# A change to a kernel

A Trainium2 kernel in raw Bass. Each change is traced through the code before it is run; then its result is given, and at the end why.

## The inputs

From the reference program:

~~~python
D_MODEL = 1024
BATCH = 1
SEQ = 512
DEPTH = 1
DEC_BATCH = 1
DEC_SEQ = 64
PAST_LEN = 128
CHUNK = 64
D_MIX = D_MODEL
POOL_WIDTH = D_MIX // 2
POOL_WINDOWS = (2, 4, 8, 16)
POOL_GROUPS = len(POOL_WINDOWS)
POOL_GROUP = POOL_WIDTH // POOL_GROUPS
POOL_HIST = max(POOL_WINDOWS) - 1
GLA_HEADS = 4
GLA_DV = (D_MIX - POOL_WIDTH) // GLA_HEADS
GLA_DK = GLA_DV // 2
GATE_RANK = 16
GATE_NORMALIZER = 16.0
N_IN = POOL_WIDTH + 2 * GLA_HEADS * GLA_DK + 2 * GLA_HEADS * GLA_DV + GATE_RANK
SPLITS = (POOL_WIDTH,
          POOL_WIDTH + GLA_HEADS * GLA_DK,
          POOL_WIDTH + 2 * GLA_HEADS * GLA_DK,
          POOL_WIDTH + 2 * GLA_HEADS * GLA_DK + GLA_HEADS * GLA_DV,
          POOL_WIDTH + 2 * GLA_HEADS * GLA_DK + 2 * GLA_HEADS * GLA_DV)
NUM_EXPERTS = 32
TOP_K = 4
EXPERT_FF = D_MODEL
SWIGLU_LIMIT = 7.0
SWIGLU_ALPHA = 1.702
MOE_BLOCK = 128
LN_EPS = 1e-5
RMS_EPS = 1e-6
kernel_name = "hybrid_pool_gla_moe_stream_step"
_drawn_inputs = setup_inputs
def setup_inputs(seed: int = 0) -> dict:
    key = jax.random.key(seed)
    ks = jax.random.split(key, 24)
    beta = (8.0 * DEPTH) ** -0.25
    nrm = lambda kk, shape, s: jax.random.normal(kk, shape, jnp.float32) * s
    return {
        "x_prompt": nrm(ks[0], (BATCH, SEQ, D_MODEL), 1.0),
        "x_sample": nrm(ks[1], (DEC_BATCH, DEC_SEQ, D_MODEL), 1.0),
        "state_pool": nrm(ks[2], (DEPTH, DEC_BATCH, POOL_HIST, POOL_WIDTH), 1.0),
        "state_gla": nrm(ks[3], (DEPTH, DEC_BATCH, GLA_HEADS, GLA_DK, GLA_DV), 1.0),
        "w_in": nrm(ks[4], (DEPTH, D_MODEL, N_IN), D_MODEL ** -0.5),
        "w_pool": nrm(ks[5], (DEPTH, POOL_GROUPS, POOL_GROUP, POOL_GROUP), POOL_GROUP ** -0.5),
        "pool_scale": 1.0 + nrm(ks[6], (DEPTH, POOL_WIDTH), 0.02),
        "w_gate_up": nrm(ks[7], (DEPTH, GATE_RANK, GLA_HEADS * GLA_DK), GATE_RANK ** -0.5),
        "b_gate": nrm(ks[8], (DEPTH, GLA_HEADS * GLA_DK), 0.01),
        "gla_norm_w": 1.0 + nrm(ks[9], (DEPTH, GLA_DV), 0.02),
        "w_out": nrm(ks[10], (DEPTH, D_MIX, D_MODEL), beta * D_MIX ** -0.5),
        "ln1_g": 1.0 + nrm(ks[11], (DEPTH, D_MODEL), 0.02),
        "ln1_b": nrm(ks[12], (DEPTH, D_MODEL), 0.01),
        "w_router": nrm(ks[13], (DEPTH, D_MODEL, NUM_EXPERTS), D_MODEL ** -0.5),
        "b_router": nrm(ks[14], (DEPTH, NUM_EXPERTS), 0.01),
        "w_gu": nrm(ks[15], (DEPTH, NUM_EXPERTS, D_MODEL, 2 * EXPERT_FF), D_MODEL ** -0.5),
        "b_gu": nrm(ks[16], (DEPTH, NUM_EXPERTS, 2 * EXPERT_FF), 0.01),
        "w_down": nrm(ks[17], (DEPTH, NUM_EXPERTS, EXPERT_FF, D_MODEL), beta * EXPERT_FF ** -0.5),
        "b_down": nrm(ks[18], (DEPTH, NUM_EXPERTS, D_MODEL), 0.01),
        "ln2_g": 1.0 + nrm(ks[19], (DEPTH, D_MODEL), 0.02),
        "ln2_b": nrm(ks[20], (DEPTH, D_MODEL), 0.01),
    }
def setup_inputs(seed=0):
    import zlib
    import numpy as np
    out = dict(_drawn_inputs(seed))
    spreads = {}
    factors = {'pool_scale': 2.768,
     'b_gate': 7.911,
     'b_router': 2.938,
     'b_gu': 8.0,
     'b_down': 8.0,
     'ln2_g': 2.834,
     'ln2_b': 5.898}
    for name, (base, spread) in spreads.items():
        noise = np.random.default_rng([zlib.crc32(name.encode()), seed]).standard_normal(out[name].shape)
        drawn = base * np.exp(spread * noise) if base else spread * noise
        out[name] = __import__('jax').numpy.asarray(drawn.astype(out[name].dtype))
    for name, factor in factors.items():
        out[name] = (out[name] * factor).astype(out[name].dtype)
    return out
~~~

## The kernel

This version passes the check below. Parts that the changes do not touch are left out, as marked.

~~~python
import concourse.bass as bass
from concourse import mybir
from contextlib import ExitStack
F32 = mybir.dt.float32
I32 = mybir.dt.int32
U32 = mybir.dt.uint32
F16 = mybir.dt.float16
ALU = mybir.AluOpType
ACT = mybir.ActivationFunctionType
AX = mybir.AxisListType
P = 128
D = 1024
KT = D // P
PROMPT, SAMPLE = 512, 64
TOK = PROMPT + SAMPLE
TILES = 5
ROWS = [P, P, P, P, SAMPLE]
RUN = 5
SHORT = 3
PLACES = PROMPT + SHORT + SAMPLE + 1
HOLD = PLACES // RUN
SPAN = P * RUN
CHUNK = 64
NCH = TOK // CHUNK
# ... lines 25 to 30 left out
E = 32
TOPK = 4
FF = 1024
BLK = 96
MAXB = -(-TOK // BLK)
# ... lines 36 to 39 left out
LN_EPS, RMS_EPS = 1e-5, 1e-6
GATE_NORM = 16.0
LIMIT, SWISH = 7.0, 1.702
W_UP, X_UP = 1024.0, 256.0
ROW_BUFS = 4
BUFS = 8
DOWN = 1.0 / (W_UP * X_UP)
CLAMP = 80.0 * GATE_NORM
def build(nc, x_prompt, x_sample, state_pool, state_gla, w_in, w_pool, pool_scale, w_gate_up,
          b_gate, gla_norm_w, w_out, ln1_g, ln1_b, w_router, b_router, w_gu, b_gu, w_down,
          b_down, ln2_g, ln2_b, y_prompt, y_sample, pool_prompt, gla_prompt, pool_sample,
          gla_sample):
    with ExitStack() as ctx:
# ... lines 53 to 59 stand in the diff
                        wide[1][:, 512:1024]]
        h_dram = nc.dram_tensor("h_rows", (SPAN, D), F32, kind="Internal").ap()
        part_dram = nc.dram_tensor("part_rows", (TOPK * SPAN, D), F32, kind="Internal").ap()
        def slot(s, a, b):
            return ring[:, s * SLOT:(s + 1) * SLOT].rearrange("p (a b) -> p a b", a=a)
        cursor = [0]
        def take(n, at=None):
# ... lines 67 to 73 stand in the diff
        tri = take(P)
        iota1 = take(P)
        iota_e = take(E)
        wr_sb = take(KT * E).rearrange("p (k e) -> p k e", e=E)
        br_sb = take(E)
# ... lines 79 to 85 stand in the diff
        n_over = take(2)
        n_over_i = take(2).bitcast(I32)
        small = take(96)
        A = cursor[0]
        xh, xl = [take(KT * TOK // 2).bitcast(F16).rearrange("p (k t) -> p k t", k=KT) for _ in range(2)]
        ext = take(GROUPS * EXTW).rearrange("p (g t) -> p g t", g=GROUPS)
        qk_at = cursor[0]
        qk = take(4 * TOK).rearrange("p (m t) -> p m t", m=4)
        dec_at = cursor[0]
        G = take(2 * TOK).rearrange("p (m t) -> p m t", m=2)
        B = take(2 * TOK).rearrange("p (m t) -> p m t", m=2)
        X = take(2 * TOK).rearrange("p (m t) -> p m t", m=2)
        zeros = work[:, 19887:19887 + 512]
        r = take(TILES * 512).rearrange("p (t e) -> p t e", t=TILES)
        wglr = take(KT * RANK).rearrange("p (k r) -> p k r", k=KT)
        glr_hl = [take(KT * RANK // 2).bitcast(F16).rearrange("p (k r) -> p k r", k=KT) for _ in range(2)]
# ... lines 102 to 109 left out
        xn = ring[:, 6 * SLOT:6 * SLOT + TILES * D].rearrange("p (t d) -> p t d", t=TILES)
        o_nat = ring[:, 6 * SLOT + 5120:6 * SLOT + 7680].rearrange("p (t e) -> p t e", t=TILES)
        tail7 = 6 * SLOT + 5120
        glrT = ring[0:RANK, tail7:tail7 + TOK]
        wgu16 = ring[0:RANK, tail7 + TOK:tail7 + TOK + 256]
        aux = ring[0:7, tail7 + 1920:tail7 + 1920 + P]
        hist = ring[0:HIST, tail7 + 832:tail7 + 832 + 512]
        keep = ring[:, tail7 + 1344:tail7 + 1344 + TOK]
# ... lines 118 to 129 left out
        bguT = take((E + 1) * 16, A + PLACES).rearrange("p (e f) -> p e f", f=16)
        pick, pick_g = [take(TOPK * E, dec_at + 3456 + i * TOPK * E).rearrange("p (k e) -> p k e", k=TOPK)
                        for i in range(2)]
        hT = [take(KT * P, A + 2304 + i * KT * P).rearrange("p (k t) -> p k t", k=KT)
              for i in range(2)]
        oT = take(4 * TOK, qk_at).rearrange("p (m t) -> p m t", m=4)
        sig = take(TILES * 512, dec_at).rearrange("p (t e) -> p t e", t=TILES)
        lng = take(D, dec_at)
        lnb = take(D, dec_at + D)
        cursor[0] = A + 2304
        g1 = take(4 * BLK).rearrange("p (c s) -> p c s", c=4)
        u1 = take(4 * BLK).rearrange("p (c s) -> p c s", c=4)
        sg = take(4 * BLK).rearrange("p (c s) -> p c s", c=4)
# ... lines 143 to 156 stand in the diff
            return work[:, at:at + n // 2].bitcast(F16)
        end_tok = [small[0:BLK, 92 + i:93 + i] for i in range(2)]
        y31_hi = half_at(A, D)
# ... lines 160 to 174 stand in the diff
        whi, wlo = split_w[:BUFS], split_w[BUFS:]
        orow_at = cursor[0]
        bd = work[BLK:P, orow_at:orow_at + D]
        orow = take(D)[0:BLK, :]
        cur = take(2)
        cur_i = take(2).bitcast(I32)
        before = take(E * (MAXB - 1))
# ... lines 182 to 187 stand in the diff
        yt = run(2 * D)
        part = [run(2 * D + RUN * D * (j + 1)) for j in range(TOPK - 1)]
        assert 2 * D + 2 * RUN * D <= 3 * SLOT and 2 * D + 4 * RUN * D <= 6 * SLOT
        part.append(work[:, dec_at:dec_at + RUN * D].rearrange("p (t d) -> p t d", t=RUN))
        assert dec_at + RUN * D <= orow_at
        x_in = [sem(f"x_in{t}") for t in range(TILES)]
        small_in, later_in = sem("small_in"), sem("later_in")
        slot_in = [sem(f"slot_in{s}") for s in range(RING)]
        split_done, down_read = sem("split_done"), sem("down_read")
        made = sem("made")
        xT_filled, xT_hi, xT_out = sem("xT_filled"), sem("xT_hi"), sem("xT_out")
        win_hi, win_lo = sem("win_hi"), sem("win_lo")
        glr_hi, glr_lo = sem("glr_hi"), sem("glr_lo")
# ... lines 201 to 223 left out
        routed, ranked = sem("routed"), sem("ranked")
        pos_ready = sem("pos_ready")
        gatesT_ready, gatesT_out, gatesT_zero = sem("gatesT_ready"), sem("gatesT_out"), sem("gatesT_zero")
        bd_in = sem("bd_in")
        h_in, part_in = sem("h_in"), [sem(f"part_in{j}") for j in range(TOPK)]
        zeroed, tok_known = sem("zeroed"), sem("tok_known")
        end_tok_known, end_hot_made = sem("end_tok_known"), sem("end_hot_made")
        bd_hi, bd_split = sem("bd_hi"), sem("bd_split")
        y30_high, y31_high, last_weighed = sem("y30_high"), sem("y31_high"), sem("last_weighed")
        gates_hi, gates_lo = sem("gates_hi"), sem("gates_lo")
        last_ready, sum_ready, sum_sent = sem("last_ready"), sem("sum_ready"), sem("sum_sent")
        square_done = sem("square_done")
        cnt_done = sem("cnt_done")
# ... lines 237 to 242 stand in the diff
        gate_free, gate_min = sem("gate_free"), sem("gate_min")
        up_free, up_clip, sig_done, gate_up = sem("up_free"), sem("up_clip"), sem("sig_done"), sem("gate_up")
        hm_done, out_ready = sem("hm_done"), sem("out_ready")
        scattered = sem("scattered")
        passed = sem("passed")
        ov_setup, ov_known, ov_pick = sem("ov_setup"), sem("ov_known"), sem("ov_pick")
        ov_place = sem("ov_place")
        acc_out, ln2_in = sem("acc_out"), sem("ln2_in")
        y_done, y_stored = sem("y_done"), sem("y_stored")
        N_SMALL, N_LATER = 6, 4
        MADE = 9 + GROUPS + 2
        PIECES = [("qk", 512, 4, 2), ("v", 1024, 5, 3), ("u", 0, 0, 4), ("r", 1536, 1, 5)]
        KINDS = [piece[0] for piece in PIECES]
        def parts(p):
            at = PIECES[p][3] * SLOT
            return [ring[:, at + i * SLOT // 2:at + (i + 1) * SLOT // 2].bitcast(F16)
                    .rearrange("p (k n) -> p k n", k=KT) for i in range(2)]
# ... lines 260 to 286 left out
            def step(ins):
                ins.then_inc(s, 1)
                n[0] += 1
                eng.wait_ge(s, n[0])
            return step
        block = ctx.enter_context(nc.Block())
# ... lines 293 to 295 left out
        def packed(s, u):
            at = s * SLOT + (u % 4) * KT * P
            return ring[:, at:at + KT * P].rearrange("p (k n) -> p k n", k=KT)
# ... lines 299 to 307 left out
        def _(sp):
# ... lines 309 to 323 left out
            assert len(loads) == N_SMALL + N_LATER
            for p, (_, c, s, _) in enumerate(PIECES):
# ... lines 326 to 339 left out
            def load(e, i, s):
                src = w_gu[bass.ds(e, 1), i] if i < 4 else w_down[bass.ds(e, 1), i - 4]
# ... lines 342 to 392 left out
        def _(pool):
            step = in_order(pool, pool_order)
            step(pool.memset(ident, 0.0))
            pool.affine_select(out=ident, in_=ident, compare_op=ALU.not_equal, fill=1.0, base=0,
# ... lines 397 to 402 left out
            pool.iota(iota1, pattern=[[1, P]], base=1, channel_multiplier=0,
# ... lines 404 to 416 left out
            for g in range(GROUPS):
                pool.tensor_scalar(rcnt[:, g, :], iota1[:, 0:16], float(2 << g), None, ALU.min)\
# ... lines 419 to 430 left out
            for g in range(GROUPS):
                u = ext[:, g, :]
                src, dst, other = u, pool_a, pool_b
                for k in range(g + 1):
                    d = 1 << k
                    lo = 2 * d - 1
                    step(pool.tensor_tensor(dst[:, lo:], src[:, lo:], src[:, lo - d:EXTW - d], ALU.add))
# ... lines 438 to 461 left out
            step(pool.memset(xg, 0.0))
# ... lines 463 to 467 left out
            def gather(m, q, q2):
                pool.wait_ge(rows_known, m + 1)
                if not isinstance(m, int):
# ... lines 471 to 473 left out
                pool.indirect_dma_start(xg, None, h_dram,
                                        bass.IndirectOffsetOnAxis(ap=tok_i[q], axis=0),
                                        bounds_check=PLACES - 1, oob_is_err=False)\
                    .then_inc(gathered[q2], 16)
            def scatter(n, p):
                if isinstance(n, int):
                    pool.wait_ge(dst_known, n + 1)
                    pool.wait_ge(out_ready, n + 2)
                else:
                    hold(pool, dst_known, n + 1)
                    hold(pool, out_ready, n + 1)
                pool.indirect_dma_start(part_dram, bass.IndirectOffsetOnAxis(ap=dst_i[p], axis=0),
# ... lines 486 to 489 left out
            for n in range(E):
                if n + 2 < E:
                    gather(n + 2, (n + 2) % ROW_BUFS, n % 2)
                if n == 1:
                    pool.iota(tok_row, pattern=[[1, RUN], [RUN, HOLD]], base=0, channel_multiplier=0,
                              allow_small_or_imprecise_dtypes=True).then_inc(tok_known, 1)
                if n + 2 < E:
                    scatter(n, n % ROW_BUFS)
# ... lines 498 to 505 left out
            for t in range(RUN):
                n = HOLD
                pool.wait_ge(square_done, t + 1)
                step(pool.tensor_scalar(small[0:n, 48 + t:49 + t], small[0:n, 48 + t:49 + t], LN_EPS / ALPHA ** 2,
                                        None, ALU.add))
# ... lines 511 to 513 left out
        def _(act):
# ... lines 515 to 547 left out
            def split_hi(j):
# ... lines 549 to 553 left out
                act.activation(parts(p)[0][:, :, b * P:(b + 1) * P], src[:, :, b * P:(b + 1) * P], ACT.Copy,
                               scale=W_UP).then_inc(win_hi, 1)
# ... lines 556 to 564 left out
            for i in range(END["gk"]):
                if i == 4:
                    act.wait_ge(small_in, 16 * N_SMALL)
                    act.activation(glr_hl[0], wglr, ACT.Copy, scale=W_UP).then_inc(glr_hi, 1)
# ... lines 569 to 641 left out
            def rows_hi(m, q):
                for b in range(2):
                    act.wait_ge(gT_ready, m * 2 + (b + 1))
                    act.activation(xhi[q][:, 4 * b:4 * b + 4, :], bank[b][:, 0:4 * BLK]
                                   .rearrange("p (k s) -> p k s", k=4), ACT.Copy, scale=X_UP).then_inc(gT_hi, 1)
            def hi(n, u, s, got):
# ... lines 648 to 650 left out
                act.activation(whi[u % BUFS], packed(s, u), ACT.Copy, scale=W_UP).then_inc(hi_done, 1)
# ... lines 652 to 655 left out
            def weigh(n, p):
                act.wait_ge(down_read, down_done(n))
                if not isinstance(n, int):
# ... lines 659 to 661 left out
                act.activation(orow, wide[1 if isinstance(n, int) else 0][0:BLK, :], ACT.Copy, scale=slots[p][:, 5:6])\
# ... lines 663 to 666 left out
            for n in range(E):
# ... lines 668 to 680 left out
                if n + 2 < E:
                    weigh(n, n % ROW_BUFS)
                elif n + 1 < E:
                    act.wait_ge(down_read, down_done(n))
                    act.activation(y30_hi[0:BLK, :], wide[1][0:BLK, :], ACT.Copy, scale=slots[n % ROW_BUFS][:, 5:6])\
# ... lines 686 to 688 left out
            act.activation(gatesT[:, 0:PROMPT], bank[0][0:E, :], ACT.Copy).then_inc(gatesT_out, 1)
            act.activation(gatesT[:, PROMPT + SHORT:PROMPT + SHORT + SAMPLE], bank[1][0:E, 0:SAMPLE], ACT.Copy)\
               .then_inc(gatesT_out, 1)
            act.wait_ge(gatesT_out, 2)
            act.activation(hot30[BLK:P, :].rearrange("e (t p) -> e t p", t=RUN),
                           gatesT.rearrange("e (p t) -> e t p", t=RUN), ACT.Copy).then_inc(gates_hi, 1)
            act.wait_ge(down_read, down_done(E - 1))
            act.activation(y31_hi[0:BLK, :], wide[1][0:BLK, :], ACT.Copy, scale=slots[(E - 1) % ROW_BUFS][:, 5:6])\
# ... lines 697 to 708 left out
            for t in range(RUN):
                n = HOLD
                act.wait_ge(sum_ready, t + 1)
                act.activation(part[0][0:n, t, :], yt[0:n, t, :], ACT.Square, scale=D ** -0.5,
                               bias=small[0:n, 40 + t:41 + t], accum_out=small[0:n, 48 + t:49 + t]).then_inc(square_done, 1)
        @block.tensor
        def _(pe):
            def mm(out, w, x, start, stop):
                return pe.matmul(out, w, x, start=start, stop=stop, skip_group_check=True)
            pe.wait_ge(made, 1)
            for t in range(TILES):
                n = ROWS[t]
                pe.wait_ge(x_in[t], 16)
                for b in range(2):
# ... lines 723 to 725 left out
                    for k in range(4):
                        last = pe.transpose(banks[b][:, k * P:k * P + n],
                                            xn[0:n, t, (4 * b + k) * P:(4 * b + k + 1) * P], ident[0:n, 0:n])
                    last.then_inc(xT_filled, 1)
            pe.wait_ge(xT_out, 10)
            def unit_out(i):
# ... lines 732 to 743 left out
                if kind == "gk":
                    pe.wait_ge(proj_out, END["glr"])
                    last = mm(pb[:, 0:n], wgu16[:, m * P:(m + 1) * P], glrT[:, a:a + n], True, True)
                wh, wl = glr_hl if kind == "glr" else parts(KINDS.index(kind)) if kind != "gk" else (None, None)
                xs = slice(a, a + n)
                for k in range(KT if kind != "gk" else 0):
                    if kind in ("v", "r"):
                        mm(pb[0:n, :], xh[:, k, xs], wh[:, k, :], k == 0, False)
                        mm(pb[0:n, :], xh[:, k, xs], wl[:, k, :], False, False)
                        last = mm(pb[0:n, :], xl[:, k, xs], wh[:, k, :], False, k == KT - 1)
                    else:
                        o = pb[0:RANK, 0:n] if kind == "glr" else pb[:, 0:n]
                        c = slice(0, RANK) if kind == "glr" else slice(m * P, (m + 1) * P)
                        mm(o, wh[:, k, c], xh[:, k, xs], k == 0, False)
                        mm(o, wh[:, k, c], xl[:, k, xs], False, False)
                        last = mm(o, wl[:, k, c], xh[:, k, xs], False, k == KT - 1)
                last.then_inc(proj_ready, 1)
            for i in range(END["v"]):
                if i == END["qk"]:
                    pe.wait_ge(small_in, 16 * N_SMALL)
                    for g in range(GROUPS):
                        pe.transpose(banks[0][:, g * P:g * P + HIST], hist[:, g * P:(g + 1) * P],
                                     ident[0:HIST, 0:HIST])
                    pe.transpose(banks[0][:, 32:39], aux, ident[0:7, 0:7]).then_inc(xT_filled, 1)
# ... lines 768 to 771 left out
            def kbl_tokens(f):
                if f >= 2:
                    pe.wait_ge(kbl_out, f - 1)
                for c in range(2 * f, min(2 * f + 2, NCH)):
                    for m in range(2):
                        last = pe.transpose(banks[f % 2][0:CHUNK, (c % 2) * 256 + m * P:(c % 2) * 256 + (m + 1) * P],
                                            kblT[:, m, c * CHUNK:(c + 1) * CHUNK], ident)
                last.then_inc(kbl_T, 1)
            def scores(f):
                if f >= 2:
                    pe.wait_ge(att_out, f - 1)
                for c in range(2 * f, min(2 * f + 2, NCH)):
                    for h in range(HEADS):
                        o = (c % 2) * 256 + h * CHUNK
                        last = mm(banks[2 + f % 2][0:CHUNK, o:o + CHUNK],
                                  kd[:, h, c * CHUNK:(c + 1) * CHUNK], qd[:, c, h, :], True, True)
                last.then_inc(att_ready, 1)
            def history():
                pe.wait_ge(proj_out, END["u"])
                pe.wait_ge(att_out, 5)
                for st, c0 in enumerate((SEG_S - HIST, EXTW - HIST)):
                    for g in range(GROUPS):
                        last = pe.transpose(banks[2 + st][0:HIST, g * P:(g + 1) * P],
                                            ext[:, g, c0:c0 + HIST], ident)
                last.then_inc(state_T, 1)
            def z_product(i):
# ... lines 798 to 805 left out
                mm(z_bank(i)[:, 0:n], wp_sb[:, g, :], ext[:, g, a:a + n], True, True).then_inc(z_ready, 1)
            def chunk(i):
# ... lines 808 to 813 left out
                for h in range(HEADS):
                    last = mm(banks[i % 2][0:DK, h * DV:(h + 1) * DV], kbln[:, c, h * DK:(h + 1) * DK],
# ... lines 816 to 823 left out
                for h in range(HEADS):
                    o = banks[4 + i % 2][0:CHUNK, h * DV:(h + 1) * DV]
                    mm(o, attT[:, c, h, :], v64[:, c, h * DV:(h + 1) * DV], True, False)
                    last = mm(o, qb[:, h, c * CHUNK:(c + 1) * CHUNK], S[:, h, :], False, True)
# ... lines 828 to 841 left out
            def mix(t, half):
# ... lines 843 to 846 left out
                for k in range(4 * half, 4 * half + 4):
                    w = ext[:, k, t * P:t * P + n] if k < 4 else oT[:, k - 4, t * P:t * P + n]
                    for c in range(2):
                        last = mm(wide[t % 2][0:n, c * 512:(c + 1) * 512], w,
                                  slot(4 + half, 4, 1024)[:, k % 4, c * 512:(c + 1) * 512],
                                  k == 0, k == KT - 1)
# ... lines 853 to 860 left out
            for t in range(TILES):
# ... lines 862 to 865 left out
                for m in range(4):
                    last = pe.transpose(banks[t % 2][:, m * P:m * P + n], o_nat[0:n, t, m * P:(m + 1) * P],
                                        ident[0:n, 0:n])
# ... lines 869 to 872 left out
            def hT_and_logits(t):
                n = ROWS[t]
                pe.wait_ge(h_done, t + 1)
                for b in range(2):
                    pe.wait_ge(hT_out, 2 * t - 1 + b) if t else pe.wait_ge(oT_out, TILES)
                    for k in range(4):
                        last = pe.transpose(banks[b][:, k * P:k * P + n],
                                            xn[0:n, t, (4 * b + k) * P:(4 * b + k + 1) * P], ident[0:n, 0:n])
# ... lines 881 to 884 left out
                for k in range(KT):
                    last = mm(banks[2][0:n, 0:E], hT[t % 2][:, k, 0:n], wr_sb[:, k, :], k == 0, k == KT - 1)
                last.then_inc(logit_ready, 1)
            def positions(t):
# ... lines 889 to 896 left out
                for s in range(t):
                    mm(o, ones[:, 0:n], member[:, s, :], s == 0, False)
                pe.wait_ge(routed, t + 1)
                mm(o, tri[0:n, 0:n], member[0:n, t, :], t == 0, True).then_inc(pos_ready, 1)
# ... lines 901 to 913 left out
            pe.wait_ge(h_stored, 16 * TILES)
            pe.nop().then_inc(split_done, 8)
            pe.nop().then_inc(down_read, 2)
            def table(m, e):
                pe.wait_ge(hot_ready, m + 1)
                if not isinstance(m, int) or m > 0:
                    pe.wait_ge(table_copied, m)
                if not isinstance(m, int) or m > 1:
                    pe.wait_ge(gT_out, m * 2 - 2)
                if isinstance(m, int) and m == 1:
                    pe.wait_ge(gT_out, 2)
                    for t in range(TILES):
                        n = ROWS[t]
# ... lines 927 to 943 stand in the diff
            def unit(n, u, q):
                half, which = u // 8, (u // 4) % 2
                out, free = ((gate_bank, gate_free), (up_bank, up_free))[which]
                if u == 0:
                    pe.wait_ge(gT_out, n * 2 + 2)
                if u % 4 == 0:
                    pe.wait_ge(free, n * 2 + (half + 1))
                if u == 8 and not isinstance(n, int):
                    pe.wait_ge(out_ready, n)
                pe.wait_ge(split_done, n * 16 + (u + 17))
                o = out[half][:, (u % 4) * BLK:(u % 4 + 1) * BLK]
                for k in range(KT):
                    mm(o, whi[u % BUFS][:, k, :], xhi[q][:, k, :], k == 0, False)
                    mm(o, whi[u % BUFS][:, k, :], xlo[q][:, k, :], False, False)
                    last = mm(o, wlo[u % BUFS][:, k, :], xhi[q][:, k, :], False, k == KT - 1)
                last.then_inc(unit_used, 1)
            def down(n, s, got):
                if isinstance(n, int):
# ... lines 962 to 965 left out
                for k in range(KT):
# ... lines 967 to 970 left out
                    for c in range(2):
                        last = mm(wide[1 if isinstance(n, int) else 0][0:BLK, c * 512:(c + 1) * 512], hm[:, k, :],
                                  w[:, k % 4, c * 512:(c + 1) * 512], k == 0, k == KT - 1)
# ... lines 974 to 977 left out
            for n in range(E):
# ... lines 979 to 984 left out
                if n + 1 == E:
                    for t in range(TILES):
                        o = bank[0][0:E, t * P:(t + 1) * P] if t < 4 else bank[1][0:E, 0:SAMPLE]
                        last = pe.transpose(o, gates[0:ROWS[t], t, :], ident[0:ROWS[t], 0:ROWS[t]])
# ... lines 989 to 1008 left out
            def half(t, lhs, rhs, start):
                for c in range(2):
                    mm(wide[t % 2][0:HOLD, c * 512:(c + 1) * 512], lhs[:, t * HOLD:(t + 1) * HOLD],
                       rhs[:, c * 512:(c + 1) * 512], start, False)
            def known(t):
                if t >= 2:
                    pe.wait_ge(sum_sent, t - 1)
                half(t, hot30, y30_hi, True)
                half(t, hot30, y30_lo, False)
                if t == 0:
                    pe.wait_ge(part_in[TOPK - 1], 16)
                for c in range(2):
                    mm(wide[t % 2][0:HOLD, c * 512:(c + 1) * 512], ident[0:HOLD, 0:HOLD],
                       part[TOPK - 1][0:HOLD, t, c * 512:(c + 1) * 512], False, False)
            def last_known(t):
                half(t, hot31, y31_hi, False)
                for c in range(2):
                    last = mm(wide[t % 2][0:HOLD, c * 512:(c + 1) * 512], hot31[0:BLK, t * HOLD:(t + 1) * HOLD],
# ... lines 1027 to 1031 left out
            pe.wait_ge(bd_split, 1)
            known(0)
            pe.wait_ge(gates_lo, 1)
            pe.wait_ge(last_weighed, 1)
            last_known(0)
            for t in range(1, RUN):
                known(t)
                last_known(t)
        @block.vector
        def _(dve):
            step = in_order(dve, dve_order)
            dve.wait_ge(made, MADE)
            step(dve.reciprocal(rcnt, rcnt))
# ... lines 1045 to 1051 stand in the diff
                    dve.wait_ge(xT_hi, 2 * t + b + 1)
                    dve.scalar_tensor_tensor(xl[:, 4 * b:4 * b + 4, t * P:t * P + n], banks[b][:, 0:4 * P]
                                             .rearrange("p (k t) -> p k t", k=4)[:, :, 0:n], X_UP,
                                             xh[:, 4 * b:4 * b + 4, t * P:t * P + n], ALU.mult, ALU.subtract)\
                       .then_inc(xT_out, 1)
            def split_lo(j):
                p, c = j // 4, slice(j % 4 * P, (j % 4 + 1) * P)
                hi, lo = parts(p)
                dve.wait_ge(win_hi, j + 1)
                dve.scalar_tensor_tensor(lo[:, :, c], slot(PIECES[p][2], 8, 512)[:, :, c], W_UP, hi[:, :, c],
                                         ALU.mult, ALU.subtract).then_inc(win_lo, 1)
            for j in range(8):
                split_lo(j)
            dve.wait_ge(glr_hi, 1)
            dve.scalar_tensor_tensor(glr_hl[1], wglr, W_UP, glr_hl[0], ALU.mult, ALU.subtract).then_inc(glr_lo, 1)
# ... lines 1067 to 1078 left out
            for m in range(2):
                step(dve.tensor_tensor_scan(B[:, m, :], keep, G[:, m, :], 0.0, ALU.mult, ALU.add))
# ... lines 1081 to 1130 left out
            def state(i, c):
# ... lines 1132 to 1135 left out
                for h in range(HEADS):
                    last = dve.scalar_tensor_tensor(S_new[:, h, :], S_old[:, h, :], decay[:, h, c:c + 1],
                                                    banks[i % 2][0:DK, h * DV:(h + 1) * DV], ALU.mult, ALU.add)
                last.then_inc(s_done, 1)
                dve.wait_ge(s_done, i + 1)
            def norm(t):
# ... lines 1142 to 1147 left out
                step(dve.tensor_reduce(stats[0:n, 32:36], sq.rearrange("p (h e) -> p h e", h=HEADS), AX.X, ALU.add))
                dve.tensor_scalar(stats[0:n, 4 * t:4 * t + 4], stats[0:n, 32:36], 1.0 / DV, RMS_EPS,
                                  ALU.mult, ALU.add).then_inc(ms_ready, 1)
# ... lines 1151 to 1165 left out
            def moments(v, n, t, eps):
# ... lines 1167 to 1170 left out
                dve.tensor_scalar(small[0:n, 48 + t:49 + t], mean[:, 1:2], eps, None, ALU.add)\
                   .then_inc(var_ready, 1)
            def normalize(v, n, t, g, b, turn):
# ... lines 1174 to 1176 left out
                return dve.scalar_tensor_tensor(v, v, small[0:n, 48 + t:49 + t], b[0:n, :], ALU.mult, ALU.add)
            def route(t):
# ... lines 1179 to 1183 left out
                step(dve.tensor_tensor(lg, banks[2][0:n, 0:E], br_sb[0:n, :], ALU.add))
# ... lines 1185 to 1193 left out
                dve.tensor_reduce(mem, each.rearrange("p k e -> p e k"), AX.X, ALU.add).then_inc(routed, 1)
# ... lines 1195 to 1199 left out
                step(dve.tensor_reduce(gate, each_g.rearrange("p k e -> p e k"), AX.X, ALU.add))
                step(dve.tensor_scalar(info[0:n, t, 0:E, 0], gate, W_UP, None, ALU.mult))
                step(dve.scalar_tensor_tensor(info[0:n, t, 0:E, 1], gate, W_UP, info[0:n, t, 0:E, 0],
                                              ALU.mult, ALU.subtract))
                step(dve.tensor_tensor_scan(info[0:n, t, 0:E, 2], ones[0:n, 0:E], mem, -float(TOPK + 1),
                                            ALU.mult, ALU.add))
            def rank_tile(t):
# ... lines 1207 to 1209 left out
                step(dve.scalar_tensor_tensor(rank[0:n, t, 0:E], o, 1.0, member[0:n, t, :], ALU.add, ALU.mult))
                dve.nop().then_inc(ranked, 1)
            dve.wait_ge(ln_in, 32)
            for t in range(TILES):
# ... lines 1214 to 1216 left out
                dve.scalar_tensor_tensor(v, v, ALPHA, wide[t % 2][0:n, :], ALU.mult, ALU.add)\
                   .then_inc(mix_used, 1)
                dve.wait_ge(mix_used, t + 1)
                moments(v, n, t, LN_EPS)
                normalize(v, n, t, lng, lnb, 0).then_inc(h_done, 1)
                if t >= 1:
                    route(t - 1)
                if t >= 2:
                    rank_tile(t - 2)
            dve.sem_inc(gate_free, 2)
            dve.sem_inc(up_free, 2)
            dve.sem_inc(hm_done, 2)
            dve.sem_inc(out_ready, 1)
            dve.sem_inc(unit_used, BUFS)
# ... lines 1231 to 1236 stand in the diff
                step(dve.tensor_reduce(n_over[:, 0:1], over.rearrange("p e j -> p (e j)"), AX.X, ALU.add))
                dve.tensor_copy(n_over_i[:, 0:1], n_over[:, 0:1]).then_inc(cnt_done, 1)
                dve.wait_ge(cnt_done, 1)
            def onehot(m, e, first=None):
                if not isinstance(m, int) or m > 0:
                    dve.wait_ge(table_ready, m)
                if first is not None:
                    dve.tensor_scalar(small[:, 59:64], rank[:, :, bass.ds(e, 1)].rearrange("p t a -> p (t a)"),
                                      first, None, ALU.subtract).then_inc(ov_place, 1)
                    dve.wait_ge(ov_place, m - (E - 1))
                for t in range(TILES):
                    n = ROWS[t]
                    place = rank[0:n, t, bass.ds(e, 1)] if first is None else small[0:n, 59 + t:60 + t]
                    last = dve.tensor_scalar(hot[0:n, t, :], iota16[0:n, :], place, 1.0 / W_UP,
                                             ALU.is_equal, ALU.mult)
                last.then_inc(hot_ready, 1)
            def rows_of(m, q, last):
                dve.wait_ge(table_ready, m + 1)
                if last is not None:
# ... lines 1256 to 1265 stand in the diff
                dve.wait_ge(dst_found, m + 1)
                dve.scalar_tensor_tensor(dst_i[q], slots[q][:, 2:3], SPAN * W_UP, dst_f, ALU.mult, ALU.add)\
                   .then_inc(dst_known, 1)
                if isinstance(m, int) and m >= E - 2:
                    dve.tensor_scalar(end_tok[m - (E - 2)], slots[q][:, 3:4], W_UP, float(PLACES), ALU.mult, ALU.add)\
                       .then_inc(end_tok_known, 1)
            def end_hot(i):
                dve.wait_ge(end_tok_known, i + 1)
                dve.tensor_scalar((hot30, hot31)[i][0:BLK, :], tok_row, end_tok[i], None, ALU.is_equal)\
                   .then_inc(end_hot_made, 1)
            def act_half(n, half, e):
                dve.wait_ge(unit_used, unit_done(n, 8 * half + 3))
                gb = bank[2] if half == 0 else wide[0][:, 0:512]
                ub = bank[3] if half == 0 else wide[0][:, 512:1024]
                def bias(c):
                    b = bguT[:, bass.ds(e, 1), c:c + 4].rearrange("p a c -> p (a c)").unsqueeze(2)
# ... lines 1282 to 1284 left out
                dve.scalar_tensor_tensor(g1, tile(gb), DOWN, bias(4 * half), ALU.mult, ALU.add)\
# ... lines 1286 to 1289 left out
                dve.scalar_tensor_tensor(u1, tile(ub), DOWN, bias(8 + 4 * half), ALU.mult, ALU.add)\
# ... lines 1291 to 1296 left out
                dve.scalar_tensor_tensor(u1, u1, 1.0, g1, ALU.add, ALU.mult).then_inc(gate_up, 1)
# ... lines 1298 to 1300 left out
            def rows_lo(m, q):
                for b in range(2):
                    dve.wait_ge(gT_hi, m * 2 + (b + 1))
                    dve.scalar_tensor_tensor(xlo[q][:, 4 * b:4 * b + 4, :], bank[b][:, 0:4 * BLK]
                                             .rearrange("p (k s) -> p k s", k=4), X_UP,
                                             xhi[q][:, 4 * b:4 * b + 4, :], ALU.mult, ALU.subtract)\
                       .then_inc(gT_out, 1)
            def lo(n, u, s):
                dve.wait_ge(hi_done, n * 16 + (u + 1))
                dve.wait_ge(unit_used, unit_done(n, u) - BUFS)
                dve.scalar_tensor_tensor(wlo[u % BUFS], packed(s, u), W_UP, whi[u % BUFS],
                                         ALU.mult, ALU.subtract).then_inc(split_done, 1)
            onehot(0, 0)
            rows_of(0, 0, None)
            dve.wait_ge(late_in, 16)
# ... lines 1316 to 1321 stand in the diff
                lo(0, u, piece_slot(0, u // 4))
            rows_of(1, 1, None)
            for u in range(6, BUFS):
                lo(0, u, piece_slot(0, u // 4))
            for n in range(E):
                if n + 2 < E:
                    onehot(n + 2, n + 2)
                for u in range(BUFS, 14):
                    lo(n, u, piece_slot(n, u // 4))
                    if n == E - 1 and u == BUFS + 1:
                        dve.wait_ge(y30_high, 1)
                        dve.scalar_tensor_tensor(y30_lo[0:BLK, :], wide[1][0:BLK, :], slots[(E - 2) % ROW_BUFS][:, 5:6],
                                                 y30_hi[0:BLK, :], ALU.mult, ALU.subtract).then_inc(out_ready, 1)
                act_half(n, 0, n)
                if n + 2 < E:
                    rows_of(n + 2, (n + 2) % ROW_BUFS, n - 2 if n >= 2 else None)
                if n == 1:
                    counts()
                if n == 5:
                    dve.wait_ge(bd_hi, 1)
# ... lines 1342 to 1358 stand in the diff
                              hot30[BLK:P, :].rearrange("e (t p) -> e t p", t=RUN), ALU.subtract).then_inc(gates_lo, 1)
            more = dve.value_load(n_over_i[0:1, 0:1], min_val=0, max_val=E)
            with dve.If(more > 0):
                dve.wait_ge(made, MADE + 2)
                flat = over.rearrange("p e j -> p (e j)")
                dve.memset(val_one, 1.0).then_inc(ov_setup, 1)
                dve.wait_ge(ov_setup, 1)
                dve.tensor_tensor_scan(before, val_one, flat, 0.0, ALU.mult, ALU.add).then_inc(ov_setup, 1)
                dve.wait_ge(ov_setup, 2)
                dve.tensor_tensor(before, before, flat, ALU.mult).then_inc(ov_setup, 1)
                dve.wait_ge(ov_setup, 3)
                with dve.Fori(0, more) as b:
                    dve.wait_ge(down_read, down_done(b + (E - 1)))
                    number = iota1[:, bass.ds(b, 1)]
                    for i, val in enumerate((val_e, val_b)):
                        dve.scalar_tensor_tensor(val_one, before, number, val, ALU.is_equal, ALU.mult,
                                                 accum_out=cur[:, i:i + 1]).then_inc(ov_pick, 1)
                        dve.wait_ge(ov_pick, b * 2 + (i + 1))
                    dve.tensor_copy(cur_i, cur).then_inc(ov_known, 1)
                    hold(dve, ov_known, b + 1)
                    e = dve.value_load(cur_i[0:1, 0:1], min_val=0, max_val=E - 1)
# ... lines 1380 to 1385 stand in the diff
                        lo(b + E, u, u // 4)
                    act_half(b + E, 1, e)
            def add(j):
                dve.wait_ge(part_in[j], 16)
                step(dve.tensor_tensor(yt[0:HOLD], yt[0:HOLD], part[j][0:HOLD], ALU.add))
            dve.wait_ge(h_in, 16)
            add(0)
            add(1)
            dve.wait_ge(y31_high, 1)
            dve.scalar_tensor_tensor(y31_lo[0:BLK, :], wide[1][0:BLK, :], slots[(E - 1) % ROW_BUFS][:, 5:6],
                                     y31_hi[0:BLK, :], ALU.mult, ALU.subtract).then_inc(last_weighed, 1)
            add(2)
            def total(t):
# ... lines 1399 to 1401 left out
                dve.scalar_tensor_tensor(v, wide[t % 2][0:n, :], 1.0, v, ALU.mult, ALU.add,
                                         accum_out=small[0:n, 24 + t:25 + t]).then_inc(sum_sent, 1)
                dve.wait_ge(sum_sent, t + 1)
                dve.tensor_scalar(small[0:n, 40 + t:41 + t], small[0:n, 24 + t:25 + t], -1.0 / D ** 1.5, None, ALU.mult)\
                   .then_inc(sum_ready, 1)
                step(dve.tensor_scalar(small[0:n, 30 + t:31 + t], small[0:n, 24 + t:25 + t], -1.0 / D, None, ALU.mult))
            def normal(t):
# ... lines 1409 to 1411 left out
                step(dve.scalar_tensor_tensor(v, v, small[0:n, 30 + t:31 + t], g2n[0:n, :], ALU.add, ALU.mult))
                dve.wait_ge(std_ready, TILES + t + 1)
                dve.scalar_tensor_tensor(v, v, small[0:n, 48 + t:49 + t], b2n[0:n, :], ALU.mult, ALU.add)\
# ... lines 1415 to 1426 left out
def kernel(**inputs):
# ... lines 1428 to 1433 left out
    laid["w_gu"] = np.asarray(inputs["w_gu"]).reshape(E, KT, P, 2, 2, 4, P).transpose(0, 4, 3, 2, 5, 1, 6)\
        .reshape(E, 4, P, SLOT)
    laid["w_down"] = np.asarray(inputs["w_down"]).reshape(E, 2, 4, P, D).transpose(0, 1, 3, 2, 4)\
        .reshape(E, 2, P, SLOT)
    laid["b_gu"] = np.asarray(inputs["b_gu"]).reshape(E, 16, P).transpose(2, 0, 1)
    for name in ("ln2_g", "ln2_b"):
        laid[name] = np.broadcast_to(np.asarray(inputs[name]).reshape(1, D), (P, D))
# ... lines 1441 to 1449 left out
~~~

## The check

Each version is built for the chip and then run in the instruction-level simulator with its race detector on. The run must end, and the outputs must be finite and agree with the reference within bounds. A version can fail by a data race, a semaphore race, a deadlock, NaN or inf, wrong values, a read of memory that it has not written, or a refusal by the build. The simulator fills memory that was never written with NaN and refuses most reads of bytes that still belong to an earlier tile.

## Change 1, to the kernel above

~~~diff
--- before.py
+++ after.py
@@ -53,7 +53,7 @@
         def sem(name):
             return ctx.enter_context(nc.semaphore(name))
         ring = ctx.enter_context(nc.sbuf_tensor("ring", [P, RING * SLOT], F32))
-        work = ctx.enter_context(nc.sbuf_tensor("work", [P, 20408], F32))
+        work = ctx.enter_context(nc.sbuf_tensor("work", [P, 20440], F32))
         bank = [ctx.enter_context(nc.psum_tensor(f"bank{i}", [P, 512], F32)) for i in range(4)]
         wide = [ctx.enter_context(nc.psum_tensor(f"wide{i}", [P, 1024], F32)) for i in range(2)]
         banks = bank + [wide[0][:, 0:512], wide[0][:, 512:1024], wide[1][:, 0:512],
@@ -67,7 +67,7 @@
             if at is None:
                 at = cursor[0]
                 cursor[0] += n
-                assert cursor[0] <= 20408, cursor[0]
+                assert cursor[0] <= 20440, cursor[0]
             return work[:, at:at + n]
         ident = take(P)
         ones = take(P)
@@ -79,7 +79,6 @@
         rank = take(TILES * (E + 1)).rearrange("p (t e) -> p t e", t=TILES)
         info = take(TILES * (E + 1) * 2).bitcast(F16).rearrange("p (t e c) -> p t e c", t=TILES, c=4)
         gates = take(TILES * E).rearrange("p (t e) -> p t e", t=TILES)
-        iota16 = take(BLK // 2).bitcast(F16)
         member = take(TILES * E).rearrange("p (t e) -> p t e", t=TILES)
         count = take(E)
         over = take(E * (MAXB - 1)).rearrange("p (e j) -> p e j", e=E)
@@ -143,14 +142,16 @@
         hm = take(KT * BLK).rearrange("p (k s) -> p k s", k=KT)
         assert cursor[0] <= A + KT * TOK
         cursor[0] = A + KT * TOK
-        hot = take(TILES * BLK // 2).bitcast(F16).rearrange("p (t s) -> p t s", t=TILES)
+        hot = take(TILES * P // 2).bitcast(F16).rearrange("p (t s) -> p t s", t=TILES)
+        found = [take(4) for _ in range(ROW_BUFS)]
         slots = [take(8)[0:BLK, :] for _ in range(ROW_BUFS)]
-        tok_i = [take(1).bitcast(I32)[0:BLK, :] for _ in range(ROW_BUFS)]
+        tok_i = [take(1).bitcast(I32) for _ in range(ROW_BUFS)]
         dst_i = [take(1).bitcast(I32)[0:BLK, :] for _ in range(ROW_BUFS)]
         dst_f = take(1)[0:BLK, :]
+        gatesT = work[BLK:P, cursor[0]:cursor[0] + PLACES]
         tok_row = take(PLACES)[0:BLK, :]
-        gatesT = work[BLK:P, cursor[0]:cursor[0] + PLACES]
-        xg = take(D)[0:BLK, :]
+        xg = take(D)
+        used = take(P)
         def half_words(n, a):
             return take(n).bitcast(F16).rearrange("p (a b) -> p a b", a=a)
         def half_at(at, n):
@@ -160,15 +161,14 @@
         y30_hi, y30_lo = half_at(A + PLACES + 528, D), half_at(A + PLACES + 528 + D // 2, D)
         assert PLACES + 528 + D <= 2304 and D // 2 <= PLACES
         hot31 = half_at(A + 2304 + 12 * BLK + KT * BLK, PLACES)
-        assert 2304 + 20 * BLK + PLACES // 2 <= KT * TOK
+        iota16 = half_at(A + 2304 + 20 * BLK + PLACES // 2, P)
+        assert 2304 + 20 * BLK + PLACES // 2 + P // 2 <= KT * TOK
         xhi0, xlo0 = [half_words(KT * BLK // 2, KT) for _ in range(2)]
         y31_lo = half_at(cursor[0], D)
         xhi1, xlo1 = [half_words(KT * BLK // 2, KT) for _ in range(2)]
         xhi, xlo = [xhi0, xhi1], [xlo0, xlo1]
         assert D // 2 <= KT * BLK
         split_w = [half_words(KT * P // 2, KT) for _ in range(2)]
-        hot30 = half_at(cursor[0], PLACES)
-        cursor[0] += PLACES // 2
         assert cursor[0] <= dec_at, (cursor[0], dec_at)
         cursor[0] = dec_at
         split_w += [half_words(KT * P // 2, KT) for _ in range(2 * BUFS - 2)]
@@ -182,6 +182,8 @@
         val_e = take(E * (MAXB - 1))
         val_b = take(E * (MAXB - 1))
         val_one = take(E * (MAXB - 1))
+        hot30 = half_at(cursor[0], PLACES)
+        take(PLACES // 2)
         g2n, b2n = ring[:, 0:D], ring[:, D:2 * D]
         def run(at):
             return ring[:, at:at + RUN * D].rearrange("p (t d) -> p t d", t=RUN)
@@ -237,6 +239,7 @@
         states_out = sem("states_out")
         hot_ready, table_ready, rows_known = sem("hot_ready"), sem("table_ready"), sem("rows_known")
         table_copied, dst_found, dst_known = sem("table_copied"), sem("dst_found"), sem("dst_known")
+        sel_ready = sem("sel_ready")
         gathered = [sem(f"gathered{i}") for i in range(2)]
         gT_ready, gT_hi, gT_out = sem("gT_ready"), sem("gT_hi"), sem("gT_out")
         hi_done, unit_used = sem("hi_done"), sem("unit_used")
@@ -927,17 +930,20 @@
                         mm(bank[0][:, 448:448 + E], ones[0:n, :], member[0:n, t, :], t == 0, t == TILES - 1)
                 for t in range(TILES):
                     n = ROWS[t]
-                    last = mm(bank[0][0:BLK, 480:484], hot[0:n, t, :], info[0:n, t, bass.ds(e, 1), :],
+                    last = mm(bank[0][:, 480:484], hot[0:n, t, :], info[0:n, t, bass.ds(e, 1), :],
                               t == 0, t == TILES - 1)
                 last.then_inc(table_ready, 1)
             def rows(m, q, got, tables):
+                pe.wait_ge(table_copied, tables)
+                if not isinstance(m, int) or m > 0:
+                    pe.wait_ge(dst_known, m)
+                mm(bank[0][0:BLK, 484:488], used[:, 0:BLK], found[m % ROW_BUFS if isinstance(m, int) else 0], True, True)\
+                    .then_inc(sel_ready, 1)
                 pe.wait_ge(gathered[q], got)
-                pe.wait_ge(table_copied, tables)
                 for b in range(2):
                     for k in range(4):
-                        last = pe.transpose(bank[b][:, k * BLK:(k + 1) * BLK],
-                                            xg[:, (4 * b + k) * P:(4 * b + k + 1) * P],
-                                            ident[0:BLK, 0:BLK])
+                        last = pe.transpose(bank[b][:, k * BLK:k * BLK + P],
+                                            xg[:, (4 * b + k) * P:(4 * b + k + 1) * P], used)
                     last.then_inc(gT_ready, 1)
             gate_bank = [bank[2], wide[0][:, 0:512]]
             up_bank = [bank[3], wide[0][:, 512:1024]]
@@ -1045,7 +1051,6 @@
             step(dve.memset(info, 0.0))
             step(dve.tensor_scalar(info[:, :, :, 3], small[:, 54:54 + TILES].unsqueeze(2).to_broadcast([P, TILES, E + 1]),
                                    float(PLACES), None, ALU.subtract))
-            step(dve.tensor_copy(iota16, iota1[:, 0:BLK]))
             for t in range(TILES):
                 n = ROWS[t]
                 for b in range(2):
@@ -1231,6 +1236,17 @@
             route(TILES - 1)
             rank_tile(TILES - 2)
             rank_tile(TILES - 1)
+            step(dve.memset(iota16, -1.0))
+            four = ident.rearrange("p (g d) -> p g d", d=4)
+            step(dve.tensor_copy(used[:, 0:BLK].rearrange("p (g d) -> p g d", d=3), four[:, :, 0:3]))
+            step(dve.tensor_copy(used[:, BLK:P].rearrange("p (g d) -> p g d", d=1), four[:, :, 3:4]))
+            from_rank = iota1[:, 0:BLK].rearrange("p (d x a c e) -> p d x a c e", d=3, x=2, a=2, c=4)
+            to_place = iota16.rearrange("p (a b c e d) -> p a b c e d", a=2, b=2, c=4, e=2)
+            for b in range(2):
+                for odd in range(2):
+                    for a in range(2):
+                        step(dve.tensor_copy(to_place[:, a, b, :, odd, 0:3].rearrange("p c d -> p d c"),
+                                             from_rank[:, :, b ^ odd, a, :, odd]))
             def counts():
                 for j in range(MAXB - 1):
                     step(dve.tensor_scalar(over[:, :, j], count, float(BLK * (j + 1)), None, ALU.is_gt))
@@ -1256,10 +1272,13 @@
                     dve.wait_ge(scattered, last * 16 + 16)
                 if isinstance(m, int) and m == 1:
                     step(dve.tensor_copy(count, bank[0][:, 448:448 + E]))
-                dve.tensor_copy(slots[q][:, 0:4], bank[0][0:BLK, 480:484]).then_inc(table_copied, 1)
+                dve.tensor_copy(found[q], bank[0][:, 480:484]).then_inc(table_copied, 1)
                 dve.wait_ge(table_copied, m + 1)
-                dve.tensor_scalar(tok_i[q], slots[q][:, 3:4], W_UP, float(PLACES), ALU.mult, ALU.add)\
+                dve.tensor_scalar(tok_i[q], found[q][:, 3:4], W_UP, float(PLACES), ALU.mult, ALU.add)\
                    .then_inc(rows_known, 1)
+            def places_of(m, q):
+                dve.wait_ge(sel_ready, m + 1)
+                step(dve.tensor_copy(slots[q][:, 0:4], bank[0][0:BLK, 484:488]))
                 dve.tensor_scalar(dst_f, slots[q][:, 3:4], W_UP, float(PLACES + TOPK * SPAN), ALU.mult, ALU.add)\
                    .then_inc(dst_found, 1)
                 dve.tensor_tensor(slots[q][:, 5:6], slots[q][:, 0:1], slots[q][:, 1:2], ALU.add)
@@ -1316,6 +1335,7 @@
             for u in range(3):
                 lo(0, u, piece_slot(0, u // 4))
             rows_lo(0, 0)
+            places_of(0, 0)
             lo(0, 3, piece_slot(0, 0))
             onehot(1, 1)
             for u in range(4, 6):
@@ -1342,17 +1362,17 @@
                     dve.tensor_tensor(y30_lo[BLK:P, :], bd, y30_hi[BLK:P, :], ALU.subtract).then_inc(bd_split, 1)
                 if n == 6:
                     dve.memset(gatesT, 0.0).then_inc(gatesT_zero, 1)
-                if n == E - 2:
-                    dve.wait_ge(tok_known, 1)
-                    end_hot(0)
-                    end_hot(1)
                 for u in range(14, 16):
                     lo(n, u, piece_slot(n, u // 4))
                 act_half(n, 1, n)
                 if n + 1 < E:
                     rows_lo(n + 1, (n + 1) % 2)
+                    places_of(n + 1, (n + 1) % ROW_BUFS)
                     for u in range(BUFS):
                         lo(n + 1, u, piece_slot(n + 1, u // 4))
+            dve.wait_ge(tok_known, 1)
+            end_hot(0)
+            end_hot(1)
             dve.wait_ge(gates_hi, 1)
             dve.tensor_tensor(hot31[BLK:P, :].rearrange("e (t p) -> e t p", t=RUN),
                               gatesT.rearrange("e (p t) -> e t p", t=RUN),
@@ -1380,6 +1400,7 @@
                     onehot(b + E, e, cur[:, 1:2])
                     rows_of(b + E, 0, b + (E - 3))
                     rows_lo(b + E, 0)
+                    places_of(b + E, 0)
                     for u in range(16):
                         if u == 14:
                             act_half(b + E, 0, e)
~~~

### Trace

1. The hunks, in the diff's order.
- `work` and the `take` assert grow from 20408 to 20440 words.
- `iota16` leaves the early area and becomes `half_at(A + 2304 + 20*BLK + PLACES//2, P)`.
- `hot` goes from 96 to 128 columns. `found` (four buffers of 4 words) and `used` (128 words) are new. `tok_i` and `xg` take all 128 partitions.
- `hot30` moves behind `val_one`.
- Semaphore `sel_ready` is new.
- `table` writes 128 rows of `bank[0][:, 480:484]`. `rows` adds a select product into `bank[0][0:BLK, 484:488]` and transposes 128 rows of `xg` through `used`.
- The early `iota16` copy goes. Writes of `iota16` and `used` follow `rank_tile(TILES - 1)`.
- `rows_of` is split: `found` and `tok_i` stay there, and `places_of` does the rest after `rows_lo`.
- Both `end_hot` calls move behind the expert loop.
- The overflow loop gains `places_of(b + E, 0)`.

2. Is the place map consistent? `used` column 3g+d is `ident` column 4g+d for d<3, and column 96+g is `ident` column 4g+3. `iota16` index is 64a+32b+8c+4odd+d, and its source rank is 32d+16x+8a+2c+e+1 with x = b^odd and e = odd. The eight copies are each [P,3,4] and cover 96 different ranks once. Places with d=3 keep -1. Non-members have rank 0, which matches neither -1 nor any of 1..96. The map holds.

3. What happens at unused places? `found` there is 0, so `tok_i` is 580, above `bounds_check=PLACES - 1` = 579. The gather skips the row, and `pool.memset(xg, 0.0)` left it zero. In overflow, rank 95 minus 96 is -1 and matches all 32 unused places. Those rows go only to columns 96 and up of `used`, and the select product reads `used[:, 0:BLK]`. The extra match is discarded.

4. Transpose columns: k=0 writes 0..127, k=1 96..223, k=2 192..319, k=3 288..415. Each one's surplus 32 columns are overwritten by the next, and the last surplus is 384..415, outside the 384 columns read. Counts at 448..479, the table at 480..483 and the selection at 484..487 stay untouched. The Trainium skill's PSUM page says that `first_mm` clears bits, not data. No accumulation group is open in bank 0 then, since the table products ended before `table_copied`.

5. Can `places_of` read bank 0 while TensorE writes it? `places_of(m)` follows `rows_lo(m)`, whose second wait is `gT_hi` = 2m+2, so both transpose groups and both ScalarE reads are over. For the next table: `table(1)` waits `hot_ready` 2, from `onehot(1)`, behind `places_of(0)` on VectorE. In a middle trip n=10, `onehot(12)` comes after `places_of(10)`, and that call's bank read is in a `step` that waits for completion. `table(12)` is therefore held. The next select product also waits `dst_known` at m. At the last expert the gate transposes write `bank[0][0:E, ...]`. The lines before them are left out. A preceding `unit(31, 0)` would wait `split_done` 31*16+17, incremented by `lo(31, 0)`, after `places_of(31)`. The printed lines do not show its position.

6. Does the static path circulate? For m=0, VectorE posts `table_copied` 1 and `rows_known` 1. TensorE runs the select product before waiting for the gather, and `sel_ready` 1 satisfies `places_of(0)`. The `scattered` wait is still in `rows_of`, before that slot's `dst_i` is rewritten. No cycle appears.

7. Memory. `iota16` ends at A+2304+1920+290+64 = A+4578, below A+4608, and past both `hT` buffers (A+4352). It is written before `onehot(0)`. The region before `dec_at` gains 80+16+128 = 224 words and loses 290. The region after gains 290, partly offset by the 48 words removed early. The total rests on sizes left out, such as `EXTW`, so it cannot be formed exactly. `gatesT` and `tok_row` share columns but not partitions.

8. `end_hot` now runs after the loop. `hot30[0:BLK]` is written by VectorE and `hot30[BLK:P]` by ScalarE, different rows. Neither `end_hot` uses a `gates_hi` result, and the wait for it follows them. `end_tok` sits in `small` columns 92 and 93. That closes.

9. Now the overflow call. `places_of` holds `step(dve.tensor_copy(slots[q][:, 0:4], bank[0][0:BLK, 484:488]))`. The printed body of `step` is `ins.then_inc(s, 1)`, `n[0] += 1`, `eng.wait_ge(s, n[0])`, with `n[0]` a Python count kept while the program is built. The call `places_of(b + E, 0)` stands within `with dve.If(more > 0)` and `dve.Fori(0, more)`. Is any older `step` there? The printed lines use `ov_setup`, `ov_pick`, `ov_known` and `ov_place`; `rows_of` reaches its own `step` only for integer m == 1. This is the new one.

10. Run it with symbols. Let N be `n[0]` before the If. Building the body makes it N+1. At run time with `more` = 0 the body is skipped and `s` stays N. Behind the If, `add(0)` does `step(dve.tensor_tensor(yt...))`: `n[0]` becomes N+2, `s` rises to N+1, and VectorE waits for N+2. Only later VectorE instructions would raise it, so the wait never ends. `sum_ready` is never posted, and ScalarE and GpSimd stop too.
With `more` = 1 the numbers agree. With `more` = 2, `s` has one too many and later `step` waits pass before their instruction completes, so the ordering is lost.

11. Which value of `more` do the inputs give? There are 576 tokens times 4 over 32 experts, a mean of 72 against a block of 96. A binomial spread is sqrt(576 * 0.125 * 0.875), about 8. `b_router` has standard deviation about 0.03 and column norms vary a few per cent, which widens it only a little. An expert above 96 lies about 2.5 to 3 deviations out, so zero overflow blocks is the most likely case, though not certain.

12. Weighing. The place permutation, the bank 0 traffic and the new operands hold as far as printed. The fault is the build-time counted `step` inside a run-time branch. With zero overflow blocks it hangs on every schedule at `add(0)`. With exactly one block the version could pass, and with more a race is possible. The forecast is a hang after the expert loop.

Verdict before the run: it deadlocks (chance of passing: 10 in 100).

### Result

The version deadlocked.

~~~text
DeadlockException: Deadlock detected!
simulate(): machine quiescent with 60 timeline(s) still parked — deadlock:
  core 0 I-1062: parked on SemWait { wait: SyncWait { sync_type: semaphore, id: 197, ant_name: Some("square_done"), wait_mode: sem_ge_imm, wait_value: Some(1), wait_reg: None }, receive_overhead_ns: 35 }
  core 0 I-19261: parked on SemWait { wait: SyncWait { sync_type: semaphore, id: 191, ant_name: Some("last_weighed"), wait_mode: sem_ge_imm, wait_value: Some(1), wait_reg: None }, receive_overhead_ns: 29 }
[cut]
~~~

## Trying a fix

Steps 9 and 10 found this fault. The cut message has TensorE parked on `last_weighed` 1 and GpSimd on `square_done` 1, both behind VectorE's `add(0)`. A repair can use a run-time count for the copy in `places_of`; `rows_of` steps only for integer m.

~~~diff
--- before.py
+++ after.py
@@ -240,5 +240,5 @@
         hot_ready, table_ready, rows_known = sem("hot_ready"), sem("table_ready"), sem("rows_known")
         table_copied, dst_found, dst_known = sem("table_copied"), sem("dst_found"), sem("dst_known")
-        sel_ready = sem("sel_ready")
+        sel_ready, sel_copied = sem("sel_ready"), sem("sel_copied")
         gathered = [sem(f"gathered{i}") for i in range(2)]
         gT_ready, gT_hi, gT_out = sem("gT_ready"), sem("gT_hi"), sem("gT_out")
@@ -1279,5 +1279,6 @@
             def places_of(m, q):
                 dve.wait_ge(sel_ready, m + 1)
-                step(dve.tensor_copy(slots[q][:, 0:4], bank[0][0:BLK, 484:488]))
+                dve.tensor_copy(slots[q][:, 0:4], bank[0][0:BLK, 484:488]).then_inc(sel_copied, 1)
+                dve.wait_ge(sel_copied, m + 1)
                 dve.tensor_scalar(dst_f, slots[q][:, 3:4], W_UP, float(PLACES + TOPK * SPAN), ALU.mult, ALU.add)\
                    .then_inc(dst_found, 1)
~~~

Static calls raise `sel_copied` to E, and overflow trip b waits for b + E + 1, so a skipped branch leaves no debt in `step`. The wait still holds the readers of `slots` and the next `hot_ready` behind the copy. One more semaphore is taken, likely within the 256 on the core, of which some are reserved. No space is moved. The rest of the expert loop already ran, so the main risk is a wrong value or a race after `add(0)` that the hang hid. Chance of passing: 87 in 100.

The patched version passed the check.

The run confirms that the static path now ends with values within bounds, on the simulator only, since the patched version was not run on a chip. The patch cures the fault: the copy's wait now follows m, and skipped trips leave nothing owed. It costs one semaphore and gives up no overlap or part of the change. The overflow trips were most likely not run, so their waits rest on the code. The run showed no second fault on the path that it took.

## Why change 1 failed

The rule comes from the code of `step`: its wait value is fixed while the program is built, so each built call has to run exactly once. Before the change the overflow body's printed lines kept to this. The slot copy was ordered by `table_copied`, waited for at `m + 1`, and the one `step` in `rows_of` was built only for integer m == 1.

On a chip. The same semaphore arithmetic would hang a chip whenever `more` is 0 (not run).

The trace in hindsight. Steps 9 and 10 decided it, and they hold.

The result settles step 11's doubt as likely `more` = 0. With one or more trips the semaphore would not fall short at `add(0)`.

Step 11's load estimate was statistical, not read from the code. Step 5 left TensorE's last-expert order resting on left-out lines, and step 7's space total could not be formed; the patched version keeps both and passed.

Step 10's second fault, one increment too many with `more` = 2, was not run. The patched version does not have it, since its wait value follows b.

To carry over. When a helper that counts waits at build time is added to a routine, check every call of that routine inside a run-time If or loop: compare the built count with the increments for zero, one and two trips.
